# A change to a kernel

A Trainium2 kernel in raw Bass. Each change is traced through the code before it is run; then its result is given, and at the end why.

## The inputs

From the reference program:

~~~python
D_MODEL = 1024
BATCH = 1
SEQ = 256
DEPTH = 2
DEC_BATCH = 8
DEC_SEQ = 1
PAST_LEN = 2048
PAGE_SIZE = 128
N_EVEN = (DEPTH + 1) // 2
N_ODD = DEPTH // 2
MIX_WIDTH = D_MODEL
GLA_HEADS = 4
GLA_VALUE = MIX_WIDTH // 2
GLA_DV = GLA_VALUE // GLA_HEADS
GLA_DK = GLA_DV // 2
GLA_LOWRANK = 16
GATE_NORMALIZER = 16.0
GLA_CHUNK = 64
CONV_CH = MIX_WIDTH - GLA_VALUE
CONV_K = 3
IN0_WIDTHS = (GLA_HEADS * GLA_DK, GLA_HEADS * GLA_DK, GLA_VALUE, GLA_VALUE, GLA_LOWRANK,
              CONV_CH, CONV_CH, CONV_CH)
IN0_DIM = sum(IN0_WIDTHS)
S5_WIDTH = D_MODEL
S5_GROUP = 16
S5_GROUPS = S5_WIDTH // S5_GROUP
S5_STATE = 64
D_FF = 11 * 256
N_EXPERTS = 8
TOP_K = 2
D_FF_EXPERT = 7 * D_MODEL // 2
EPS = 1e-6
kernel_name = "hybrid_gla_shortconv_s5_moe_decode_step"
~~~

The reference program's inputs, by name, type and shape:

~~~text
x_prompt: float32 [1, 256, 1024]
x_sample: float32 [8, 1, 1024]
c_prompt: float32 [1, 1024]
c_sample: float32 [8, 1024]
state_gla: float32 [8, 1, 4, 64, 128]
state_conv: float32 [8, 1, 2, 512]
state_s5_re: float32 [8, 1, 64, 64]
state_s5_im: float32 [8, 1, 64, 64]
w_ada: float32 [2, 1024, 6144]
b_ada: float32 [2, 6144]
g_norm: float32 [2, 4, 1024]
w_in0: float32 [1, 1024, 3088]
w_gate_up: float32 [1, 16, 256]
b_gate_up: float32 [1, 256]
g_head_norm: float32 [1, 128]
w_conv: float32 [1, 3, 512]
w_out0: float32 [1, 1024, 1024]
w_ffn_gate: float32 [1, 1024, 2816]
w_ffn_up: float32 [1, 1024, 2816]
w_ffn_down: float32 [1, 2816, 1024]
w_in1: float32 [1, 1024, 1024]
s5_a_re: float32 [1, 64, 64]
s5_a_im: float32 [1, 64, 64]
s5_log_dt: float32 [1, 64]
s5_b_re: float32 [1, 64, 64, 16]
s5_b_im: float32 [1, 64, 64, 16]
s5_c_re: float32 [1, 64, 16, 64]
s5_c_im: float32 [1, 64, 16, 64]
s5_d: float32 [1, 64, 16]
w_glu: float32 [1, 1024, 2048]
w_router: float32 [1, 1024, 8]
w_exp_gate: float32 [1, 8, 1024, 3584]
w_exp_up: float32 [1, 8, 1024, 3584]
w_exp_down: float32 [1, 8, 3584, 1024]
~~~

## The kernel

This version passes the check below. Parts that the changes do not touch are left out, as marked.

~~~python
from contextlib import ExitStack
import numpy as np
import concourse.bass as bass
from concourse import mybir
ALU = mybir.AluOpType
ACT = mybir.ActivationFunctionType
AX = mybir.AxisListType
F32 = mybir.dt.float32
F32R = mybir.dt.float32r
I32 = mybir.dt.int32
P = 128
D = 1024
KT = D // P
TP = 256
NS = 8
T = TP + NS
NC = 1 + NS
# ... lines 18 to 23 left out
EXPERTS = 8
# ... lines 25 to 28 left out
EPS = 1e-6
# ... lines 30 to 43 left out
TILES, _n = {}, 0
for _name, _count in (("ada0", 12), ("glr", 1), ("in0", N_IN0), ("ada1a", 4), ("gla", H), ("out0", KT),
                      ("ffn", 2 * FT), ("down", KT), ("in1", KT), ("ada1b", 8), ("glu", 2 * KT)):
    TILES[_name] = _n
    _n += _count
GROUPS = [range(i, min(i + 4, FT)) for i in range(0, FT, 4)]
# ... lines 50 to 52 left out
def hybrid_trunk(nc, x_prompt, x_sample, c_prompt, c_sample, state_gla, state_conv, state_s5_re, state_s5_im,
# ... lines 54 to 58 left out
    with ExitStack() as ctx:
        ctx.enter_context(nc.allow_non_contiguous_dma(reason="small vectors and states"))
        def sb(name, shape, dt=F32):
            return ctx.enter_context(nc.sbuf_tensor(name, shape, dt))
        def sem(name):
            return ctx.enter_context(nc.semaphore(name))
        ring = [sb(f"ring{i}", [P, PIECE]) for i in range(RING)]
        w_hi = [sb(f"w_hi{i}", [P, HALF], F32R) for i in range(3)]
        w_lo = [sb(f"w_lo{i}", [P, HALF], F32R) for i in range(3)]
        parts = sb("parts", [P, 2 * KT * T], F32R)
        xT = sb("xT", [P, KT, T])
        hT = sb("hT", [P, KT, T])
        fT = sb("fT", [P, KT, T])
        sq = sb("sq", [P, KT, T])
        rstd = sb("rstd", [P, T])
        modT = [sb(f"modT{i}", [P, 48, NC]) for i in range(2)]
        coefA = [sb(f"coefA{i}", [P, KT, NC]) for i in range(4)]
        coefG = [sb(f"coefG{i}", [P, KT, NC]) for i in range(4)]
        csT = sb("csT", [P, KT, NC])
        vecA = sb("vecA", [P, 96])
        vecB = sb("vecB", [P, 87])
        convT = sb("convT", [P, 4, 2 * NS])
        router_w = sb("router_w", [P, KT, EXPERTS])
        ident = sb("ident", [P, P])
        ones = sb("ones", [P, P])
        mean_d = sb("mean_d", [P, P])
        modrow = sb("modrow", [NC, W])
        half_rows = sb("half_rows", [P, 2])
# ... lines 87 to 92 stand in the diff
        tabi = sb("tabi", [P, 8], I32)
        ARENA = 12608
        arena = sb("arena", [P, ARENA])
        bank = [ctx.enter_context(nc.psum_tensor(f"bank{i}", [P, W], F32)) for i in range(8)]
        row_bank, ms_bank = bank[5], bank[6]
        def tile_bank(n):
            return bank[0 if TILES["ada1b"] <= n < TILES["glu"] else n % 4]
# ... lines 100 to 108 left out
        sq_flat = sq[:, :, :].rearrange("p a b -> p (a b)")
        fT_flat = fT[:, :, :].rearrange("p a b -> p (a b)")
        def bview(ap, shape, *dims):
            for d in dims:
                ap = ap.unsqueeze(d)
            return ap.broadcast_to(shape)
        xrow = view(0, 3, D)
        crow = view(3072, D, rows=NC)
# ... lines 117 to 178 left out
        before = view(9352, P)
# ... lines 180 to 204 left out
        ring_loaded = [sem(f"ring_loaded{i}") for i in range(RING)]
        half_loaded = [sem(f"half_loaded{i}") for i in range(HALVES)]
        c_loaded, vec_loaded, x_loaded, small_loaded, s0_loaded = (
            sem(n) for n in ("c_loaded", "vec_loaded", "x_loaded", "small_loaded", "s0_loaded"))
        consts_ready, v_step, p_step, a_step, t_step = (
# ... lines 210 to 217 stand in the diff
            sem(n) for n in ("tok_full", "tok_copied", "att_full", "att_masked", "ds_full", "s_ready"))
        spread_ready, kv_full, kv_added, mixed_o, mixed_y, conv_u = (
            sem(n) for n in ("spread_ready", "kv_full", "kv_added", "mixed_o", "mixed_y", "conv_u"))
        osq_ready, oms_ready, oinv_ready, orstd_ready = (
            sem(n) for n in ("osq_ready", "oms_ready", "oinv_ready", "orstd_ready"))
        s5_loaded, c_raw_loaded, s5_rows_ready, exp_ready, trig_ready, s5_cols_t, s5_cols = (
            sem(n) for n in ("s5_loaded", "c_raw_loaded", "s5_rows_ready", "exp_ready", "trig_ready", "s5_cols_t",
                             "s5_cols"))
        bb_ready, pads_ready, tr_full, tr_copied = (sem(n) for n in ("bb_ready", "pads_ready", "tr_full", "tr_copied"))
        whole_turns, turn_ready, table_ready, bu_full, bu_used, w_ready, z_ready, xre_ready, xim_ready, y_full, y_used = (
            sem(n) for n in ("whole_turns", "turn_ready", "table_ready", "bu_full", "bu_used", "w_ready", "z_ready",
                             "xre_ready", "xim_ready", "y_full", "y_used"))
        last_copied, gelu_ready, s5_t, s5_out, glu_ready, s5_stored = (
            sem(n) for n in ("last_copied", "gelu_ready", "s5_t", "s5_out", "glu_ready", "s5_stored"))
        logits_full, logits_copied, lg_full, xt_full, xt_copied, moe_consts, lg_ready, sel_ready, pos_full, jobs_ready = (
            sem(n) for n in ("logits_full", "logits_copied", "lg_full", "xt_full", "xt_copied", "moe_consts",
                             "lg_ready", "sel_ready", "pos_full", "jobs_ready"))
        first_half_used, hi_ready, lo_ready = (sem(n) for n in ("first_half_used", "hi_ready", "lo_ready"))
        gath_full, xg_hi_ready, xg_lo_ready, gate_full, up_full, g_ready, h_act_ready, ht_full, ht_hi_ready, ht_lo_ready, down_done = (
            sem(n) for n in ("gath_full", "xg_hi_ready", "xg_lo_ready", "gate_full", "up_full", "g_ready", "h_act_ready",
                             "ht_full", "ht_hi_ready", "ht_lo_ready", "down_done"))
        y_ready, pick_ready, pickw_ready, spread_full, spread_copied, back_full, back_added = (
            sem(n) for n in ("y_ready", "pick_ready", "pickw_ready", "spread_full", "spread_copied",
                             "back_full", "back_added"))
        outs_t, outs_copied, y_stored = sem("outs_t"), sem("outs_copied"), sem("y_stored")
        hid_ready, out_done = sem("hid_ready"), sem("out_done")
# ... lines 244 to 307 left out
                    body(k + EXPERTS)
            return more + EXPERTS
# ... lines 310 to 315 stand in the diff
                sp.dma_start(slot(i), src).then_inc(ring_loaded[i % RING], 16)
            def load(j, h, e, first=False):
                if not first:
                    sp.wait_ge(lo_ready, half_count(j, h - HALVES))
                elif h < 2 * RING:
                    sp.wait_ge(acc_full, used[NPIECES - RING + h // 2])
                else:
                    sp.wait_ge(xt_full, 6)
                kind, c = kinds[h // 2]
                if kind == "down":
                    at = W * c + W // 2 * (h % 2)
                    rows = w_exp_down[0].rearrange("e f n -> (e f) n")[bass.ds(e * FFE + at, W // 2), :]
                    src = rows.rearrange("(k p) n -> p k n", p=P)
                else:
# ... lines 330 to 332 left out
                    src = rows.rearrange("(k p) n -> p k n", p=P)
                to = half_ring[h % HALVES].rearrange("p (k n) -> p k n", n=D if kind == "down" else W)
                sp.dma_start(to, src).then_inc(half_loaded[h % HALVES], 16)
            def job(j, e, after):
# ... lines 337 to 346 left out
            sp.wait_ge(jobs_ready, 2)
# ... lines 348 to 350 left out
            after = expert_of(0)
# ... lines 352 to 356 left out
            njobs = more + EXPERTS
            end = sp.snap(loaded_count(njobs, 0))
            for b in range(3):
                for h in range(3 * b, min(3 * b + 3, HALVES)):
                    sp.wait_ge(half_loaded[h], end)
                sp.wait_ge(outs_copied, 2 * b + 2)
                if b < 2:
                    sp.dma_start(y_prompt[0, P * b:P * b + P, :], x_tok[:, b, :]).then_inc(y_stored, 16)
                else:
                    sp.dma_start(y_sample[:, 0, :], x_tok[0:NS, b, :]).then_inc(y_stored, 16)
            sp.wait_ge(y_stored, 48)
        @block.gpsimd
        def _(pool):
            count = [0]
            def step(ins):
                count[0] += 1
                ins.then_inc(p_step, 1)
                pool.wait_ge(p_step, count[0])
            step(pool.memset(ident[:, :], 0.0))
            pool.affine_select(out=ident[:, :], in_=ident[:, :], compare_op=ALU.not_equal, fill=1.0, base=0,
                               pattern=[[-1, P]], channel_multiplier=1).then_inc(consts_ready, 1)
# ... lines 378 to 383 stand in the diff
            step(pool.affine_select(out=attn_mask, in_=attn_mask, compare_op=ALU.is_ge, fill=0.0, base=0,
                                    pattern=[[1, P]], channel_multiplier=-1))
# ... lines 386 to 404 left out
            pool.wait_ge(acc_free, TILES["in0"] + N_IN0)
# ... lines 406 to 436 left out
            for i, src in enumerate((s5_a_re, s5_a_im)):
                pool.dma_start(s5_rows[:, i, :], src[0].rearrange("(t g) p -> t (g p)", g=2)).then_inc(s5_loaded, 16)
            pool.dma_start(log_dt[:, 0:2], s5_log_dt[0].rearrange("(t g) -> t g", g=2)).then_inc(s5_loaded, 16)
            for i, src in enumerate((s5_b_re, s5_b_im)):
                pool.dma_start(b_raw[:, i, :].rearrange("q (t i) -> q t i", i=16),
                               src[0].rearrange("(t g) p i -> (g p) t i", g=2)).then_inc(s5_loaded, 16)
            for i, src in enumerate((state_s5_re, state_s5_im)):
                pool.dma_start(s_rows[:, i, :].rearrange("q (h n) -> q h n", h=2),
                               src.rearrange("(h s) n (t g) p -> (s n t) h (g p)", h=2, g=2)).then_inc(s5_loaded, 16)
# ... lines 446 to 448 left out
            for i, src in enumerate((s5_c_re, s5_c_im)):
                pool.dma_start(c_raw[:, i, :].rearrange("q (k p) -> q k p", p=64),
                               src[0].rearrange("(k g) i p -> (g i) k p", g=8)).then_inc(c_raw_loaded, 16)
            pool.wait_ge(c_raw_loaded, 32)
            pool.wait_ge(bb_ready, 1)
            pool.wait_ge(acc_full, TILES["down"] + KT)
# ... lines 455 to 490 left out
            pool.wait_ge(glu_ready, KT)
# ... lines 492 to 505 left out
            pool.affine_select(out=valid[:, 2:3], in_=valid[:, 2:3], compare_op=ALU.is_gt, fill=0.0, base=NS,
# ... lines 507 to 512 left out
        def _(act):
            count = [0]
            tile = [0]
            norms = [0]
            def step(ins):
# ... lines 518 to 525 stand in the diff
                            (66, w_conv.rearrange("l j (t p) -> (l j t) p", p=P)),
                            (78, g_head_norm),
                            (79, s5_d.rearrange("l (t g) i -> (l t) (g i)", g=8))):
                act.dma_start(rawB[at:at + src.shape[0], :], src).then_inc(vec_loaded, 16)
            act.dma_start(conv_rows, state_conv.rearrange("s n j c -> (s n j) c")).then_inc(vec_loaded, 16)
            act.dma_start(xrow[:, 0:2, :], x_prompt[0].rearrange("(b p) d -> p b d", p=P)).then_inc(x_loaded, 16)
            act.dma_start(xrow[0:NS, 2, :], x_sample[:, 0, :]).then_inc(x_loaded, 16)
            def evac(out, func=ACT.Copy, rows=P, n=T, **more):
                act.wait_ge(acc_full, tile[0] + 1)
                act.activation(out, tile_bank(tile[0])[0:rows, 0:n], func, **more).then_inc(acc_free, 1)
                tile[0] += 1
            def ada(i):
# ... lines 538 to 548 stand in the diff
                act.wait_ge(xre_ready, j + 1)
                act.wait_ge(xim_ready, j + 1)
                act.activation(s_last[:, :, j], xri[j % 3][:, :, TP - 1], ACT.Copy)
                act.activation(s_out[:, :, :, j], xri[j % 3][:, :, TP:T], ACT.Copy).then_inc(last_copied, 1)
            act.wait_ge(start_t, 1)
            act.activation(csT[:, :, :].rearrange("p k c -> p (k c)"), bank[4][:, 0:KT * NC], ACT.Silu)\
# ... lines 555 to 562 stand in the diff
                    evac(pT[:, t, :], scale=0.125)
                elif OG <= t < CH_H:
                    evac(pT[:, t, :], ACT.Silu)
                else:
                    evac(pT[:, t, :])
            for a in range(2):
                act.wait_ge(z_full, a + 1)
                act.activation(e_pos[:, a, :], bank[6 + a][:, 0:T], ACT.Identity, bias=vecB[:, 64 + a:65 + a])\
# ... lines 571 to 573 left out
            step(act.activation(e_neg, e_neg, ACT.Exp, scale=-1.0))
            act.activation(e_neg, e_neg, ACT.Ln, bias=1.0).then_inc(gate_parts, 1)
            act.wait_ge(b_ready, 1)
            act.activation(e_pos, b_cum, ACT.Exp, scale=1.0 / 16)
            act.activation(e_neg, b_cum, ACT.Exp, scale=-1.0 / 16)
            act.wait_ge(b_ready, 2)
            act.activation(e_dec, e_dec, ACT.Exp, scale=1.0 / 16).then_inc(exps_ready, 1)
            for i in range(4):
                ada(12 + i)
            for h in range(H):
                evac(oT[:, h, :])
            act.wait_ge(acc_free, TILES["gla"] + H)
            act.activation(sq_flat[:, 0:H * T], oT.rearrange("p h t -> p (h t)"), ACT.Square).then_inc(osq_ready, 1)
            act.wait_ge(oinv_ready, 1)
            act.activation(head_rstd, head_rstd, ACT.Sqrt).then_inc(orstd_ready, 1)
# ... lines 589 to 599 stand in the diff
                        act.wait_ge(hid_ready, t - 3)
                    evac(silu_g[:, t % 4, :], ACT.Silu)
                for t in group:
                    evac(up_c[:, t % 4, :])
                if 8 in group:
# ... lines 605 to 609 left out
                    act.activation(R("sin"), R("turns"), ACT.Sin, scale=TWO_PI)
                    step(act.activation(R("cos"), R("turns"), ACT.Abs))
# ... lines 612 to 622 stand in the diff
                act.wait_ge(tr_full, 3 * k + n + 1)
                if n == 0:
# ... lines 625 to 628 left out
            def whole(j):
                if j >= 2:
                    act.wait_ge(table_ready, j - 1)
                step(act.activation(turn[j % 2], steps_t, ACT.Identity, scale=cols[:, 5, j:j + 1], bias=magic[:, :]))
                act.activation(turn[j % 2], turn[j % 2], ACT.Identity, bias=minus_magic[:, :])\
                    .then_inc(whole_turns, 1)
            def table(j):
# ... lines 636 to 638 left out
                    act.wait_ge(xim_ready, j - 2)
                tb = tables[j % 3]
# ... lines 641 to 647 stand in the diff
            for n in range(3):
                copy(0, n)
# ... lines 650 to 653 left out
            for j in range(S5T):
# ... lines 655 to 662 left out
                if j % 4 == 3:
                    ada(16 + j // 4)
# ... lines 665 to 667 left out
            act.activation(hT[:, :, :], hT[:, :, :], ACT.Gelu_apprx_tanh).then_inc(gelu_ready, 1)
# ... lines 669 to 676 left out
            for group in (range(0, 4), range(4, 8)):
                for t in group:
                    evac(fT[:, t, :])
                for t in group:
# ... lines 681 to 690 stand in the diff
                rows = P if n < 4 else NS
                act.wait_ge(xt_full, n + 1)
# ... lines 693 to 706 left out
            def job(j):
                act.activation(act_table[:, :], half_pi[:, :], ACT.Silu)
# ... lines 709 to 711 left out
                for m, (kind, c) in enumerate(kinds):
# ... lines 713 to 724 left out
                            ht_hi(c - 1)
                    if (kind, c) == ("down", NCHK - 2):
# ... lines 727 to 734 stand in the diff
            norms = [0]
            def step(ins):
                count[0] += 1
                ins.then_inc(v_step, 1)
                dve.wait_ge(v_step, count[0])
            def mod_rows(i):
                l, j = divmod(i, 12)
                dve.wait_ge(row_t, i + 1)
                rows = row_bank[:, 36 * (i % 2):36 * (i % 2) + 36].rearrange("p (t c) -> p t c", c=NC)
                b = vecA[:, 48 * l + 4 * j:48 * l + 4 * j + 4]
                dve.tensor_tensor(modT[l][:, 4 * j:4 * j + 4, :], rows, bview(b, [P, 4, NC], 2), ALU.add)\
                    .then_inc(mod_ready, 1)
            def coefs(l, part, which):
                g = [bview(vecB[:, (4 * l + 2 * part + j) * KT:(4 * l + 2 * part + j + 1) * KT], [P, KT, NC], 2)
                     for j in range(2)]
                at = 24 * part
                if which == "pre":
                    step(dve.scalar_tensor_tensor(out=coefA[2 * l + part][:, :, :], in0=modT[l][:, at + 8:at + 16, :],
                                                  scalar=1.0, in1=g[0], op0=ALU.add, op1=ALU.mult))
                else:
                    step(dve.tensor_tensor(coefG[2 * l + part][:, :, :], modT[l][:, at + 16:at + 24, :], g[1],
# ... lines 756 to 793 stand in the diff
                coefs(0, part, "pre")
                coefs(0, part, "post")
# ... lines 796 to 816 left out
            dve.tensor_copy(vs_tok, bank[4][0:NS, :]).then_inc(tok_copied, 1)
            mod_rows(12)
            dve.wait_ge(tok_full, 4)
            dve.tensor_copy(ks_tok, bank[6][0:NS, 0:256]).then_inc(tok_copied, 1)
# ... lines 821 to 823 left out
            for b in range(2):
                dve.wait_ge(att_full, b + 1)
                dve.tensor_tensor(attn[:, b, :].rearrange("p (h i) -> p h i", i=P),
                                  bank[6 + b][:, :].rearrange("p (h i) -> p h i", i=P),
                                  bview(attn_mask, [P, H, P], 1), ALU.mult).then_inc(att_masked, 1)
            for c in range(NCH):
                src = bank[(4, 6, 7, 4)[c]]
# ... lines 831 to 849 left out
            for h in range(H):
# ... lines 851 to 853 left out
                dve.tensor_tensor(spread_v[:, h % 2, :, :], bview(vs_tok[:, P * h:P * h + P], [NS, NS, P], 1),
                                  bview(ident[0:NS, 0:NS], [NS, NS, P], 2), ALU.mult).then_inc(spread_ready, 1)
                for u in range(2):
# ... lines 857 to 859 left out
                    part = s0[rows, 4 * u:4 * u + 4, h // 2, :]
                    dve.tensor_tensor(part, part, bank[(6, 7, 4)[n % 3]][rows, :].rearrange("p (s v) -> p s v", v=P),
                                      ALU.add).then_inc(kv_added, 1)
            dve.wait_ge(oms_ready, 1)
            for h in range(H):
                src = bank[5][:, 128:128 + T] if h == 3 else bank[(6, 7, 4)[h]][:, 0:T]
                ins = dve.tensor_scalar(head_rstd[:, h, :], src, 1.0 / P, EPS, ALU.mult, ALU.add)
            step(ins)
            dve.reciprocal(head_rstd, head_rstd).then_inc(oinv_ready, 1)
            dve.wait_ge(orstd_ready, 1)
            step(dve.tensor_tensor(oT, oT, head_rstd, ALU.mult))
# ... lines 871 to 877 stand in the diff
            def prepare(part):
                V = dve
                if part == 0:
                    V.wait_ge(exp_ready, 1)
                    dt = bview(log_dt[:, 2:4], [S5T, 2, 64], 2)
# ... lines 883 to 893 left out
                    step(V.reciprocal(R("den"), R("den")))
# ... lines 895 to 908 left out
            for t in range(FT):
                group = GROUPS[t // 4]
                dve.wait_ge(acc_free, TILES["ffn"] + group[0] + len(group) + t + 1)
# ... lines 912 to 919 left out
            f = [bview(cols[:, 3 + i, :], [P, S5T, 16], 2) for i in range(2)]
# ... lines 921 to 930 left out
            ab = [bview(cols[:, 1 + i, :], [P, NS, S5T], 1) for i in range(2)]
# ... lines 932 to 936 left out
            dve.tensor_tensor(s_in[:, 0, :, :], s_in[:, 0, :, :], s_out[:, 0, :, :], ALU.subtract)
            dve.tensor_tensor(s_in[:, 1, :, :], s_in[:, 1, :, :], s_out[:, 1, :, :], ALU.add).then_inc(s5_cols, 1)
# ... lines 939 to 945 stand in the diff
                dve.wait_ge(whole_turns, j + 1)
                t = turn[j % 2]
# ... lines 948 to 978 left out
            def s5_y(k):
                dve.wait_ge(y_full, 4 * k + 4)
                dve.scalar_tensor_tensor(out=hT[:, k, :], in0=uT[:, k, :], scalar=vecB[:, 79 + k:80 + k],
                                         in1=bank[6][:, 0:T], op0=ALU.mult, op1=ALU.add).then_inc(y_used, 1)
            rest(0)
            rest(1)
# ... lines 985 to 998 stand in the diff
            mod_rows(22)
            mod_rows(23)
# ... lines 1001 to 1003 left out
            coefs(1, 1, "post")
            for t in range(KT):
# ... lines 1006 to 1012 stand in the diff
            dve.wait_ge(lg_full, 1)
            dve.tensor_copy(lg[:, 0:2, :], bank[7][:, 0:16].rearrange("q (b e) -> q b e", e=EXPERTS))
            step(dve.tensor_copy(lg[0:NS, 2, :], bank[7][0:NS, 16:24]))
            by_e = lambda x: x.rearrange("q (b e) f -> q b e f", e=EXPERTS)
            mine, other = bview(lg, [P, 3, EXPERTS, EXPERTS], 3), bview(lg, [P, 3, EXPERTS, EXPERTS], 2)
# ... lines 1018 to 1020 left out
            dve.tensor_tensor(ex, lg, bview(m_tok, [P, 3, EXPERTS], 2), ALU.subtract).then_inc(lg_ready, 1)
            step(dve.tensor_tensor(by_e(cmp_b), by_e(cmp_b), bview(earlier, [P, 3, EXPERTS, EXPERTS], 1), ALU.mult))
# ... lines 1023 to 1027 left out
            step(dve.tensor_tensor(sel, sel, bview(valid, [P, 3, EXPERTS], 2), ALU.mult))
            dve.tensor_reduce(d_tok, comb, AX.X, ALU.add).then_inc(sel_ready, 1)
            dve.wait_ge(sel_ready, 1)
            step(dve.reciprocal(d_tok, d_tok))
            step(dve.tensor_tensor(d_tok, d_tok, valid, ALU.mult))
            step(dve.tensor_tensor(comb, comb, bview(d_tok, [P, 3, EXPERTS], 2), ALU.mult))
# ... lines 1034 to 1077 left out
            def back(j, pair):
                for k in range(2 * pair, 2 * pair + 2):
                    dve.wait_ge(back_full, KT * j + k + 1)
                    dve.tensor_tensor(fT[:, k, :], fT[:, k, :], bank[7 - k % 2][:, 0:T], ALU.add).then_inc(back_added, 1)
# ... lines 1082 to 1113 left out
            njobs = for_jobs(dve, job)
# ... lines 1115 to 1123 left out
        def _(pe):
            tile = [0]
            piece = [0]
            norms = [0]
            def mm(out, lhsT, rhs, start, stop):
                return pe.matmul(out, lhsT, rhs, start=start, stop=stop, skip_group_check=True)
            count = [0]
            def step(ins):
                count[0] += 1
                ins.then_inc(t_step, 1)
                pe.wait_ge(t_step, count[0])
            def next_tile():
                n = tile[0]
                if TILES["ada1b"] <= n <= TILES["glu"]:
                    pe.wait_ge(acc_free, n)
                elif n >= 4:
                    pe.wait_ge(acc_free, n - 3)
                tile[0] += 1
                return tile_bank(n)
# ... lines 1143 to 1147 left out
            def product(out, w, c, src, kts, first, last):
                for j, k in enumerate(kts):
                    ins = mm(out, w[:, j, c:c + P], src[:, k, :], first and j == 0, last and j == len(kts) - 1)
                return ins
            def ada_part(w, out, ks):
                for k in ks:
                    ins = mm(out[0:NC, :], csT[:, k, :], w[:, k, :], k == 0, k == KT - 1)
                if k == KT - 1:
                    ins.then_inc(acc_full, 1)
            def ada(i):
                ada_part(next_piece(), next_tile(), range(KT))
            def ada_rows(i):
                l_tile = (TILES["ada0"] + i) if i < 12 else (TILES["ada1a"] + i - 12 if i < 16 else TILES["ada1b"] + i - 16)
                pe.wait_ge(acc_free, l_tile + 1)
                if i:
                    pe.wait_ge(mod_ready, i)
                for q in range(4):
# ... lines 1165 to 1187 stand in the diff
            for k in range(4):
# ... lines 1189 to 1216 stand in the diff
            for a in range(2):
                mm(bank[6 + a][:, 0:T], gate_up_w[:, P * a:P * a + P], pT[0:LOWRANK, GLR, :], True, True)\
# ... lines 1219 to 1224 left out
            for h in range(H):
                ins = pe.transpose(bank[4][0:NS, P * h:P * h + P], pT[:, V + h, TP:T], ident[:, :])
            ins.then_inc(tok_full, 1)
            for i in range(2):
                ada(12 + i)
            ada_rows(12)
            pe.wait_ge(tok_copied, 1)
            for a in range(2):
                ins = pe.transpose(bank[6][0:NS, P * a:P * a + P], pT[:, K_ + a, TP:T], ident[:, :])
# ... lines 1234 to 1265 left out
            for n in range(2 * H):
# ... lines 1267 to 1272 left out
                mm(bank[(6, 7, 4)[n % 3]][:, :], ks_tok[:, P * (h // 2):P * (h // 2) + P],
                   spread_v[:, h % 2, 4 * u:4 * u + 4, :].rearrange("p s v -> p (s v)"), True, True).then_inc(kv_full, 1)
            pe.wait_ge(kv_added, 2 * H)
            for h in range(H):
                out = next_tile()
                rows, a = slice(64 * (h % 2), 64 * (h % 2) + 64), h // 2
                for b in range(2):
                    mm(out[:, P * b:P * b + P], v_tok[:, b, P * h:P * h + P], attn[:, b, P * h:P * h + P], b == 0, False)
                for c in range(1, NCH):
                    mm(out[:, CH * c:CH * c + CH], s_chunk[rows, c - 1, a, :], pT[rows, Q + a, CH * c:CH * c + CH],
                       False, False)
                for s in range(NS):
                    ins = mm(out[:, TP + s:TP + s + 1], s0[rows, s, a, :], pT[rows, Q + a, TP + s:TP + s + 1],
                             False, s == NS - 1)
                ins.then_inc(acc_full, 1)
            pe.wait_ge(osq_ready, 1)
            for h in range(H):
                out = bank[5][:, 128:128 + T] if h == 3 else bank[(6, 7, 4)[h]][:, 0:T]
                ins = mm(out, ones[:, :], sq_flat[:, T * h:T * h + T], True, True)
# ... lines 1292 to 1306 stand in the diff
                        ins = pe.transpose(bank[7][:, S5T * i:S5T * i + S5T], s5_rows[:, ROWS.index(name), :],
                                           ident[0:S5T, 0:S5T])
# ... lines 1309 to 1314 left out
            for i in range(4):
                outs = [next_tile()[:, 0:T] for _ in range(2)]
                for half in range(2):
# ... lines 1318 to 1320 left out
                        pe.wait_ge(hid_ready, kts[-1] + 1)
                    for j, out in enumerate(outs):
# ... lines 1323 to 1332 stand in the diff
                    pe.wait_ge(tr_copied, 3 * k + n)
                src = bb_pad.rearrange("q a b -> q (a b)") if n == 0 else c_pad[:, n - 1, :]
                for i in range(2 if n == 0 else 4):
                    ins = pe.transpose(bank[7][:, P * i:P * i + P], src[:, P * i:P * i + P], ident[:, :])
                ins.then_inc(tr_full, 1)
            def bu(j):
# ... lines 1339 to 1344 left out
                for i in range(2):
                    ins = mm(bank[1 + 2 * (j % 2) + i][:, 0:T], bbt[rows, k % 2, i, :], uT[rows, k, :], True, True)
# ... lines 1347 to 1359 left out
            pe.wait_ge(acc_free, TILES["in1"] + KT)
# ... lines 1361 to 1363 left out
            for j in range(S5T + 2):
# ... lines 1365 to 1370 left out
                if j < S5T:
                    if j % 4 == 0:
                        ada_w, ada_out = next_piece(), next_tile()
                    ada_part(ada_w, ada_out, range(2 * (j % 4), 2 * (j % 4) + 2))
                    if j % 4 == 2 and j > 4:
                        ada_rows(15 + j // 4)
            ada_rows(23)
# ... lines 1378 to 1388 left out
            pe.wait_ge(gelu_ready, 1)
            pe.wait_ge(s5_out, 2)
# ... lines 1391 to 1398 stand in the diff
                b, cols_ = n // 2, slice(P * (n // 2), min(P * (n // 2) + P, T))
                rows = cols_.stop - cols_.start
                for q in range(4):
                    ins = pe.transpose(bank[n % 4][0:rows, P * q:P * q + P], src[:, 4 * (n % 2) + q, cols_], ident[:, :])
                ins.then_inc(full, 1)
            for n in range(4):
                token_rows(hT, n, xt_full)
            pe.wait_ge(logits_copied, 1)
            for b in range(3):
                rows = P if b < 2 else NS
# ... lines 1409 to 1411 left out
            for n in range(4, 6):
                pe.wait_ge(xt_copied, n - 3)
                token_rows(hT, n, xt_full)
            pe.wait_ge(sel_ready, 1)
            for b in range(3):
                out = bank[7][:, EXPERTS * b:EXPERTS * b + EXPERTS]
                for a in range(b + 1):
                    mm(out, (before if a == b else ones[:, :]), sel[:, a, :], a == 0, a == b)
# ... lines 1420 to 1431 left out
            def back(j, pair):
                for k in range(2 * pair, 2 * pair + 2):
                    if k >= 2:
                        pe.wait_ge(back_added, KT * j + k - 1)
                    mm(bank[7 - k % 2][:, 0:T], y_job[:, k // 4, P * (k % 4):P * (k % 4) + P], spread, True, True)\
                        .then_inc(back_full, 1)
            def job(j):
# ... lines 1439 to 1460 left out
                def down(c):
# ... lines 1462 to 1477 left out
                for c in range(1, NCHK):
# ... lines 1479 to 1481 left out
                    if c == 1:
                        pe.wait_ge(back_added, KT * j + KT)
                    turn_h(c - 1)
                    hidden("up", c, up_full)
                    down(c - 1)
                    if c == 3:
                        pe.wait_ge(pickw_ready, j + 1)
                        for b in range(3):
                            rows = P if b < 2 else NS
# ... lines 1491 to 1496 left out
                down(NCHK - 1)
# ... lines 1498 to 1500 left out
            njobs = for_jobs(pe, job)
            pe.wait_ge(xg_lo_ready, 2 * njobs + 2)
            pe.wait_ge(y_ready, njobs)
            for pair in range(KT // 2):
# ... lines 1505 to 1512 stand in the diff
_INS = ["x_prompt", "x_sample", "c_prompt", "c_sample", "state_gla", "state_conv", "state_s5_re", "state_s5_im",
        "w_ada", "b_ada", "g_norm", "w_in0", "w_gate_up", "b_gate_up", "g_head_norm", "w_conv", "w_out0",
        "w_ffn_gate", "w_ffn_up", "w_ffn_down", "w_in1", "s5_a_re", "s5_a_im", "s5_log_dt", "s5_b_re", "s5_b_im",
        "s5_c_re", "s5_c_im", "s5_d", "w_glu", "w_router", "w_exp_gate", "w_exp_up", "w_exp_down"]
_OUTS = [((1, TP, D), "float32"), ((NS, 1, D), "float32"), ((1, 1, 4, 64, 128), "float32"),
         ((1, 1, 2, 512), "float32"), ((1, 1, 64, 64), "float32"), ((1, 1, 64, 64), "float32"),
         ((NS, 1, 4, 64, 128), "float32"), ((NS, 1, 2, 512), "float32"), ((NS, 1, 64, 64), "float32"),
         ((NS, 1, 64, 64), "float32")]
# ... lines 1521 to 1537 left out
~~~

## The check

Each version is built for the chip and then run in the instruction-level simulator with its race detector on. The run must end, and the outputs must be finite and agree with the reference within bounds. A version can fail by a data race, a semaphore race, a deadlock, NaN or inf, wrong values, a read of memory that it has not written, or a refusal by the build. The simulator fills memory that was never written with NaN and refuses most reads of bytes that still belong to an earlier tile.

## Change 1, to the kernel above

~~~diff
--- before.py
+++ after.py
@@ -87,6 +87,7 @@
         group_rows = sb("group_rows", [P, 8])
         minus_group_rows = sb("minus_group_rows", [P, 8])
         half_pi = sb("half_pi", [P, 1])
+        eps = sb("eps", [P, 1])
         act_table = sb("act_table", [P, 1])
         magic = sb("magic", [P, 1])
         minus_magic = sb("minus_magic", [P, 1])
@@ -210,8 +211,8 @@
             sem(n) for n in ("consts_ready", "v_step", "p_step", "a_step", "t_step"))
         start_t, start_copied, cs_ready = (sem(n) for n in ("start_t", "start_copied", "cs_ready"))
         acc_full, acc_free, row_t, mod_ready = (sem(n) for n in ("acc_full", "acc_free", "row_t", "mod_ready"))
-        sq_ready, ms_ready, inv_ready, rstd_ready, h_ready, x_ready = (
-            sem(n) for n in ("sq_ready", "ms_ready", "inv_ready", "rstd_ready", "h_ready", "x_ready"))
+        sq_ready, ms_ready, root_ready, scaled_ready, h_ready, x_ready = (
+            sem(n) for n in ("sq_ready", "ms_ready", "root_ready", "scaled_ready", "h_ready", "x_ready"))
         z_full, z_copied, gate_parts, b_ready, exps_ready, kd_ready, qk_ready = (
             sem(n) for n in ("z_full", "z_copied", "gate_parts", "b_ready", "exps_ready", "kd_ready", "qk_ready"))
         tok_full, tok_copied, att_full, att_masked, ds_full, s_ready = (
@@ -310,6 +311,8 @@
         block = ctx.enter_context(nc.Block())
         @block.sync
         def _(sp):
+            sp.dma_start(crow[0:1, :], c_prompt).then_inc(c_loaded, 16)
+            sp.dma_start(crow[1:NC, :], c_sample).then_inc(c_loaded, 16)
             for i, (src, k, n) in enumerate(pieces):
                 if i >= RING:
                     sp.wait_ge(acc_full, used[i - RING])
@@ -378,6 +381,7 @@
             pool.memset(ones[:, :], 1.0)
             pool.memset(mean_d[:, :], 1.0 / D)
             pool.memset(half_pi[:, :], HALF_PI)
+            pool.memset(eps[:, :], EPS)
             pool.memset(magic[:, :], MAGIC)
             pool.memset(minus_magic[:, :], -MAGIC).then_inc(consts_ready, 1)
             step(pool.memset(attn_mask, 1.0))
@@ -518,8 +522,6 @@
                 count[0] += 1
                 ins.then_inc(a_step, 1)
                 act.wait_ge(a_step, count[0])
-            act.dma_start(crow[0:1, :], c_prompt).then_inc(c_loaded, 16)
-            act.dma_start(crow[1:NC, :], c_sample).then_inc(c_loaded, 16)
             act.dma_start(rawA, b_ada.rearrange("l (t p) -> (l t) p", p=P)).then_inc(vec_loaded, 16)
             for at, src in ((0, g_norm.rearrange("l j (t p) -> (l j t) p", p=P)),
                             (64, b_gate_up.rearrange("l (t p) -> (l t) p", p=P)),
@@ -538,11 +540,27 @@
                 if i:
                     act.wait_ge(row_t, i)
                 evac(modrow[:, :], rows=NC, n=W)
-            def norm(src):
-                act.activation(sq[:, :, :], src[:, :, :], ACT.Square).then_inc(sq_ready, 1)
+            def square(k, src):
+                act.activation(sq[:, k, :], src, ACT.Square).then_inc(sq_ready, 1)
+            def evac_f(k):
+                act.wait_ge(acc_full, tile[0] + 1)
+                square(k, tile_bank(tile[0])[:, 0:T])
+                evac(fT[:, k, :])
+            def root():
+                act.activation(act_table[:, :], half_pi[:, :], ACT.Sqrt)
+                act.wait_ge(ms_ready, norms[0] + 1)
+                act.activation(rstd[:, :], ms_bank[:, 0:T], ACT.Sqrt, bias=eps[:, :]).then_inc(root_ready, 1)
                 norms[0] += 1
-                act.wait_ge(inv_ready, norms[0])
-                act.activation(rstd[:, :], rstd[:, :], ACT.Sqrt).then_inc(rstd_ready, 1)
+            def squares_of_x(n):
+                for k in range(KT):
+                    act.wait_ge(x_ready, KT * n + k + 1)
+                    square(k, xT[:, k, :])
+            def affine(l, part, n):
+                A, B = coefA[2 * l + part], modT[l][:, 24 * part:24 * part + 8, :]
+                for k in range(KT):
+                    act.wait_ge(scaled_ready, KT * n + k + 1)
+                    act.activation(hT[:, k, 0:TP], sq[:, k, 0:TP], ACT.Identity, scale=A[:, k, 0:1],
+                                   bias=B[:, k, 0:1]).then_inc(h_ready, 1)
             def R(name):
                 return s5_rows[:, ROWS.index(name), :]
             def last_states(j):
@@ -555,8 +573,12 @@
                 .then_inc(cs_ready, 1)
             for i in range(12):
                 ada(i)
-            act.wait_ge(x_ready, 1)
-            norm(xT)
+                if i == 6:
+                    for k in range(KT):
+                        act.wait_ge(start_copied, k + 2)
+                        square(k, xT[:, k, :])
+            root()
+            affine(0, 0, 0)
             evac(pT[0:LOWRANK, GLR, :], rows=LOWRANK)
             for t in range(N_IN0):
                 if t < K_:
@@ -589,11 +611,11 @@
             act.wait_ge(kv_added, 2 * H)
             act.wait_ge(out_done, 16 * 12)
             for t in range(KT):
-                evac(fT[:, t, :])
-            act.wait_ge(acc_free, TILES["out0"] + KT)
-            norm(fT)
-            act.wait_ge(x_ready, 2)
-            norm(xT)
+                evac_f(t)
+            root()
+            squares_of_x(0)
+            root()
+            affine(0, 1, 1)
             for group in GROUPS:
                 for t in group:
                     if t >= 4:
@@ -612,11 +634,11 @@
                     act.activation(R("cos"), R("cos"), ACT.Sin, scale=-TWO_PI, bias=half_pi[0:S5T, :])\
                         .then_inc(trig_ready, 1)
             for t in range(KT):
-                evac(fT[:, t, :])
-            act.wait_ge(acc_free, TILES["down"] + KT)
-            norm(fT)
-            act.wait_ge(x_ready, 3)
-            norm(xT)
+                evac_f(t)
+            root()
+            squares_of_x(1)
+            root()
+            affine(1, 0, 2)
             for t in range(KT):
                 evac(uT[:, t, :])
             def copy(k, n):
@@ -641,7 +663,6 @@
                 step(act.activation(tb[:, 0, :], turn[j % 2], ACT.Abs))
                 act.activation(tb[:, 0, :], tb[:, 0, :], ACT.Sin, scale=-TWO_PI, bias=half_pi[:, :])
                 act.activation(tb[:, 1, :], turn[j % 2], ACT.Sin, scale=TWO_PI).then_inc(table_ready, 1)
-            act.wait_ge(h_ready, 3)
             act.wait_ge(s5_cols, 1)
             act.wait_ge(consts_ready, 5)
             act.wait_ge(s5_cols, 2)
@@ -681,10 +702,13 @@
                     if t >= 4:
                         act.wait_ge(glu_ready, t - 3)
                     evac(zg_sig[:, t % 4, :], ACT.Sigmoid)
-            act.wait_ge(glu_ready, KT)
-            norm(fT)
-            act.wait_ge(x_ready, 4)
-            norm(xT)
+                for t in group:
+                    act.wait_ge(glu_ready, t + 1)
+                    square(t, fT[:, t, :])
+            root()
+            squares_of_x(2)
+            root()
+            affine(1, 1, 3)
             act.wait_ge(logits_full, 1)
             act.activation(logits_t, bank[7][0:EXPERTS, 0:T], ACT.Copy).then_inc(logits_copied, 1)
             for n in range(6):
@@ -727,8 +751,10 @@
                         ht_hi(NCHK - 1)
                         xg_hi(j + 1)
             njobs = for_jobs(act, job)
-            act.wait_ge(back_added, KT * njobs + KT)
-            norm(fT)
+            for k in range(KT):
+                act.wait_ge(back_added, KT * njobs + k + 1)
+                square(k, fT[:, k, :])
+            root()
         @block.vector
         def _(dve):
             count = [0]
@@ -756,38 +782,46 @@
                                            ALU.mult))
             def inverse():
                 norms[0] += 1
-                dve.wait_ge(ms_ready, norms[0])
-                step(dve.tensor_scalar(rstd[:, :], ms_bank[:, 0:T], EPS, None, ALU.add))
-                dve.reciprocal(rstd[:, :], rstd[:, :]).then_inc(inv_ready, 1)
-                dve.wait_ge(rstd_ready, norms[0])
+                dve.wait_ge(root_ready, norms[0])
+                step(dve.reciprocal(rstd[:, :], rstd[:, :]))
+            wide_rstd = bview(rstd[:, TP:T], [P, KT, NS], 1)
             def pre(l, part):
                 inverse()
                 A, B = coefA[2 * l + part], modT[l][:, 24 * part:24 * part + 8, :]
-                step(dve.tensor_tensor(sq[:, :, :], xT[:, :, :], bview(rstd[:, :], [P, KT, T], 1), ALU.mult))
+                step(dve.tensor_tensor(sq[:, :, TP:T], xT[:, :, TP:T], wide_rstd, ALU.mult))
+                step(dve.tensor_tensor(sq[:, :, TP:T], sq[:, :, TP:T], A[:, :, 1:NC], ALU.mult))
+                dve.tensor_tensor(hT[:, :, TP:T], sq[:, :, TP:T], B[:, :, 1:NC], ALU.add)
                 for k in range(KT):
-                    dve.tensor_scalar(hT[:, k, 0:TP], sq[:, k, 0:TP], A[:, k, 0:1], B[:, k, 0:1], ALU.mult, ALU.add)
-                step(dve.tensor_tensor(hT[:, :, TP:T], sq[:, :, TP:T], A[:, :, 1:NC], ALU.mult))
-                dve.tensor_tensor(hT[:, :, TP:T], hT[:, :, TP:T], B[:, :, 1:NC], ALU.add).then_inc(h_ready, 1)
+                    dve.tensor_tensor(sq[:, k, 0:TP], xT[:, k, 0:TP], rstd[:, 0:TP], ALU.mult).then_inc(scaled_ready, 1)
             def post(l, part):
                 inverse()
                 G = coefG[2 * l + part]
-                step(dve.tensor_tensor(sq[:, :, :], fT[:, :, :], bview(rstd[:, :], [P, KT, T], 1), ALU.mult))
+                step(dve.tensor_tensor(sq[:, :, TP:T], fT[:, :, TP:T], wide_rstd, ALU.mult))
+                step(dve.tensor_tensor(sq[:, :, TP:T], sq[:, :, TP:T], G[:, :, 1:NC], ALU.mult))
+                dve.tensor_tensor(xT[:, :, TP:T], xT[:, :, TP:T], sq[:, :, TP:T], ALU.add)
+                def scaled(k):
+                    count[0] += 1
+                    dve.tensor_tensor(sq[:, k, 0:TP], fT[:, k, 0:TP], rstd[:, 0:TP], ALU.mult).then_inc(v_step, 1)
+                    return count[0]
+                done = scaled(0)
                 for k in range(KT):
+                    after = scaled(k + 1) if k + 1 < KT else None
+                    dve.wait_ge(v_step, done)
                     dve.scalar_tensor_tensor(out=xT[:, k, 0:TP], in0=sq[:, k, 0:TP], scalar=G[:, k, 0:1],
-                                             in1=xT[:, k, 0:TP], op0=ALU.mult, op1=ALU.add)
-                step(dve.tensor_tensor(sq[:, :, TP:T], sq[:, :, TP:T], G[:, :, 1:NC], ALU.mult))
-                dve.tensor_tensor(xT[:, :, TP:T], xT[:, :, TP:T], sq[:, :, TP:T], ALU.add).then_inc(x_ready, 1)
+                                             in1=xT[:, k, 0:TP], op0=ALU.mult, op1=ALU.add).then_inc(x_ready, 1)
+                    done = after
             dve.wait_ge(start_t, 2)
             dve.tensor_copy(vecA[:, :], bank[7][:, 96:192])
             dve.tensor_copy(vecB[:, :], bank[7][:, 192:279])
             dve.tensor_copy(convT[:, :, :].rearrange("p k r -> p (k r)"), bank[7][:, 288:352]).then_inc(start_copied, 1)
+            dve.wait_ge(start_copied, 1)
+            for i in range(4):
+                mod_rows(i)
             for k in range(KT):
                 dve.wait_ge(start_t, 3 + k)
                 ins = dve.tensor_copy(xT[:, k, :], bank[(6, 4)[k % 2]][:, 0:T])
                 ins.then_inc(start_copied, 1)
-            dve.wait_ge(start_copied, 1 + KT)
-            dve.engine_nop().then_inc(x_ready, 1)
-            for i in range(12):
+            for i in range(4, 12):
                 mod_rows(i)
             dve.wait_ge(mod_ready, 12)
             for part in range(2):
@@ -871,7 +905,6 @@
             dve.scalar_tensor_tensor(out=hT[:, 0:H, :], in0=oT, scalar=vecB[:, 78:79], in1=pT[:, OG:OG + 4, :],
                                      op0=ALU.mult, op1=ALU.mult).then_inc(mixed_o, 1)
             post(0, 0)
-            dve.wait_ge(x_ready, 2)
             pre(0, 1)
             def R(name):
                 return s5_rows[:, ROWS.index(name), :]
@@ -939,7 +972,6 @@
             post(0, 1)
             dve.wait_ge(mod_ready, 16)
             coefs(1, 0, "pre")
-            dve.wait_ge(x_ready, 3)
             pre(1, 0)
             dve.wait_ge(s5_cols, 2)
             def rest(j):
@@ -985,14 +1017,14 @@
             for j in range(S5T + 1):
                 if j < S5T:
                     turn_back(j)
+                if j >= 6 and j % 4 == 2:
+                    s5_y(j // 4 - 1)
                 if j:
                     scans(j - 1)
                 if j + 2 < S5T:
                     rest(j + 2)
                 if j:
                     rotate_im(j - 1)
-                if j >= 6 and j % 4 == 2:
-                    s5_y(j // 4 - 1)
                 if j % 4 == 1 and j >= 9:
                     mod_rows(14 + j // 4)
             s5_y(KT - 1)
@@ -1006,7 +1038,6 @@
                 dve.wait_ge(acc_free, TILES["glu"] + 4 * (t // 4) + 4 + t + 1)
                 dve.tensor_tensor(fT[:, t, :], fT[:, t, :], zg_sig[:, t % 4, :], ALU.mult).then_inc(glu_ready, 1)
             post(1, 0)
-            dve.wait_ge(x_ready, 4)
             pre(1, 1)
             dve.memset(fT[:, :, :], 0.0)
             dve.wait_ge(moe_consts, 1)
@@ -1165,23 +1196,33 @@
                     at = 36 * (i % 2) + NC * q
                     ins = pe.transpose(row_bank[:, at:at + NC], modrow[:, P * q:P * q + P], ident[0:NC, 0:NC])
                 ins.then_inc(row_t, 1)
-            def mean_square():
-                norms[0] += 1
-                pe.wait_ge(sq_ready, norms[0])
-                for k in range(KT):
+            def mean_square(ks=range(KT)):
+                for k in ks:
+                    pe.wait_ge(sq_ready, KT * norms[0] + k + 1)
                     ins = mm(ms_bank[:, 0:T], mean_d[:, :], sq[:, k, :], k == 0, k == KT - 1)
-                ins.then_inc(ms_ready, 1)
-            def dense(tiles, src, n_k=KT):
+                if KT - 1 in ks:
+                    ins.then_inc(ms_ready, 1)
+                    norms[0] += 1
+            def dense(tiles, src, sublayer=None, squares=False):
                 for t in range(tiles):
                     if t % 4 == 0:
                         w = next_piece()
-                    ins = product(next_tile()[:, 0:T], w, P * (t % 4), src, range(n_k), True, True)
+                    out = next_tile()[:, 0:T]
+                    for k in range(KT):
+                        if t == 0 and sublayer is not None:
+                            pe.wait_ge(h_ready, KT * sublayer + k + 1)
+                        ins = mm(out, w[:, k, P * (t % 4):P * (t % 4) + P], src[:, k, :], k == 0, k == KT - 1)
                     ins.then_inc(acc_full, 1)
+                    if squares and t:
+                        mean_square([t - 1])
             pe.wait_ge(consts_ready, 2)
             pe.wait_ge(c_loaded, 32)
             for k in range(KT):
                 ins = pe.transpose(bank[4][:, NC * k:NC * k + NC], crow[:, P * k:P * k + P], ident[0:NC, 0:NC])
             ins.then_inc(start_t, 1)
+            pe.wait_ge(cs_ready, 1)
+            ada(0)
+            ada(1)
             pe.wait_ge(vec_loaded, 16 * 7)
             pe.transpose(bank[7][:, 96:192], rawA, ident[0:96, 0:96])
             pe.transpose(bank[7][:, 192:279], rawB, ident[0:87, 0:87])
@@ -1189,28 +1230,29 @@
                 ins = pe.transpose(bank[7][:, 288 + 16 * k:304 + 16 * k], conv_rows[:, P * k:P * k + P],
                                    ident[0:16, 0:16])
             ins.then_inc(start_t, 1)
+            ada_rows(0)
+            for i in range(2, 5):
+                ada(i)
+                ada_rows(i - 1)
             pe.wait_ge(x_loaded, 32)
             for k in range(KT):
                 if k >= 2:
                     pe.wait_ge(start_copied, k)
-                if k == 1:
-                    pe.wait_ge(cs_ready, 1)
                 out = bank[(6, 4)[k % 2]]
                 for b in range(2):
                     pe.transpose(out[:, P * b:P * b + P], xrow[:, b, P * k:P * k + P], ident[:, :])
                 pe.transpose(out[:, TP:T], xrow[0:NS, 2, P * k:P * k + P], ident[0:NS, 0:NS]).then_inc(start_t, 1)
-            pe.wait_ge(cs_ready, 1)
-            for i in range(12):
+            for i in range(5, 12):
                 ada(i)
-                if i:
-                    ada_rows(i - 1)
+                ada_rows(i - 1)
+                if i == 9:
+                    pe.wait_ge(start_copied, 1 + KT)
+                    mean_square()
             ada_rows(11)
-            pe.wait_ge(start_copied, 1 + KT)
-            mean_square()
-            pe.wait_ge(h_ready, 1)
             pe.wait_ge(small_loaded, 48)
             out = next_tile()
             for k in range(KT):
+                pe.wait_ge(h_ready, k + 1)
                 ins = mm(out[0:LOWRANK, 0:T], glr_w[:, k, :], hT[:, k, :], k == 0, k == KT - 1)
             ins.then_inc(acc_full, 1)
             dense(N_IN0, hT)
@@ -1292,15 +1334,19 @@
             ins.then_inc(oms_ready, 1)
             pe.wait_ge(mixed_o, 1)
             pe.wait_ge(mixed_y, 1)
-            dense(KT, hT)
+            dense(KT, hT, squares=True)
+            mean_square([KT - 1])
             mean_square()
-            mean_square()
-            pe.wait_ge(h_ready, 2)
             for group in GROUPS:
                 for _ in ("gate", "up"):
                     w = next_piece()
                     for t in group:
-                        product(next_tile()[:, 0:T], w, P * (t % 4), hT, range(KT), True, True).then_inc(acc_full, 1)
+                        out = next_tile()[:, 0:T]
+                        for k in range(KT):
+                            if t == 0:
+                                pe.wait_ge(h_ready, KT + k + 1)
+                            ins = mm(out, w[:, k, P * (t % 4):P * (t % 4) + P], hT[:, k, :], k == 0, k == KT - 1)
+                        ins.then_inc(acc_full, 1)
                 if 16 in group:
                     pe.wait_ge(s5_rows_ready, 3)
                     for i, name in enumerate(("mag", "abre", "abim", "fre", "fim", "turns", "hi", "lo")):
@@ -1323,10 +1369,11 @@
                         ins = product(out, w, P * j, hid, kts, half == 0, half == 1)
                         if half == 1:
                             ins.then_inc(acc_full, 1)
+                if i:
+                    mean_square([2 * i - 2, 2 * i - 1])
+            mean_square([KT - 2, KT - 1])
             mean_square()
-            mean_square()
-            pe.wait_ge(h_ready, 3)
-            dense(KT, hT)
+            dense(KT, hT, sublayer=2)
             def tr(k, n):
                 pe.wait_ge(pads_ready, k + 1)
                 if k or n:
@@ -1391,8 +1438,8 @@
             dense(2 * KT, hT)
             mean_square()
             mean_square()
-            pe.wait_ge(h_ready, 4)
             for k in range(KT):
+                pe.wait_ge(h_ready, 3 * KT + k + 1)
                 ins = mm(bank[7][0:EXPERTS, 0:T], router_w[:, k, :], hT[:, k, :], k == 0, k == KT - 1)
             ins.then_inc(logits_full, 1)
             def token_rows(src, n, full):
@@ -1505,8 +1552,8 @@
                 back(njobs, pair)
             pe.wait_ge(back_added, KT * njobs + KT)
             mean_square()
-            pe.wait_ge(x_ready, 5)
             for n in range(6):
+                pe.wait_ge(x_ready, 3 * KT + 4 * (n % 2) + 4)
                 if n >= 4:
                     pe.wait_ge(outs_copied, n - 3)
                 token_rows(xT, n, outs_t)
~~~

### Trace

1. Hunks in order.
 - New `eps` [P,1] in SBUF, filled by a Pool memset. `inv_ready`/`rstd_ready` become `root_ready`/`scaled_ready`.
 - The two `crow` DMAs move from `act` to `sp`.
 - ACT: `norm` is replaced by `square`, `evac_f`, `root`, `squares_of_x` and `affine`. They touch `sq`, `rstd`, `fT`, `hT`, `act_table` and bank 6.
 - ACT call sites: squares of `xT` after ada 6, then four sublayers and the tail. `act.wait_ge(h_ready, 3)` goes.
 - DVE: `inverse`, `pre` and `post` are rewritten. `x_ready` and `scaled_ready` count 8 per sublayer. The four first `mod_rows` precede the `xT` copies, and `s5_y` moves ahead of `scans`.
 - PE: `mean_square(ks)`, `dense(..., sublayer, squares)`, reordered start, finer waits on `h_ready`, `sq_ready`, `x_ready`.

2. Start, PE against ACT and DVE. PE issues `start_t` 1, waits `cs_ready` 1 (ACT's Silu follows `start_t` 1), then runs ada(0) and ada(1). `start_t` reaches 2, which releases DVE's vector copies. `ada_rows(0)` needs `acc_free` 1, given by ACT's first evac with no `row_t` wait. Loop i=2: ada(2), ada_rows(1) needs `acc_free` 2 and `mod_ready` 1. ACT's evac 1 needs `row_t` 1, and DVE's mod_rows(0) needs the same; both are present. At i=4, ada(4) needs `acc_free` 1, and ada_rows(3) needs `mod_ready` 3. DVE runs exactly mod_rows 0..3 before the copies, so no cycle arises here.

3. The `xT` transposes. k=0 writes bank 6, k=1 bank 4. Is Silu's read of bank 4 finished? `pe.wait_ge(cs_ready, 1)` now stands earlier and covers it. k=2 waits `start_copied` 2, meaning convT plus copy 0; k=7 waits 7, meaning copy 5. Both match.

4. Squares at i==6. ACT's ada(6) needs `row_t` 6, from ada_rows(5), which PE issues after ada(6) in its i=6 trip. ada_rows(5) needs `mod_ready` 5, from mod_rows(4) after all copies. ACT then waits `start_copied` k+2: 2 for k=0, 9 for k=7. PE reaches `mean_square()` at i=9 after ada_rows(8), which needs `acc_free` 9. ACT's evacs 7 and 8 follow the squares and need `row_t` 7 and 8, from ada_rows(6) and (7). No cycle is present. `start_copied` 9 guards bank 6 against DVE's last read.

5. `eps` and `half_pi`. The eps memset sits before the one with `consts_ready` 2 on the same Pool queue, over the same partitions per core. PE waits `consts_ready` 2 before `start_t` 1, and ACT waited `start_t` 1. So the dummy Sqrt and the biased Sqrt both read written bytes. ACT reads PSUM bank 6 with a [P,1] bias, which is a legal operand. Growth is a few bytes per partition.

6. Values. The old form was sqrt(1/(ms+eps)). The new one is 1/sqrt(ms+eps), with the reciprocal in `step` before any use of `rstd`. The result is the same. `affine` computes A*sq+B with per-partition pointers, as the old `tensor_scalar` did. `wide_rstd` is [P,8] unsqueezed to [P,8,8], matching `sq[:, :, TP:T]` and `A[:, :, 1:NC]`.

7. Counts across norms. `mean_square` waits 8*norms+k+1. Norms: x; out0 f, x; down f, x; glu f, x; final f. That is eight, so `sq_ready` ends at 64. ACT makes eight sets and eight roots; DVE calls `inverse` eight times (four pre, four post). Partial calls: out0 uses [0]..[6] inside `dense`, then [7]. Down uses [0,1],[2,3],[4,5], then [6,7]. Only the call holding 7 bumps `norms`, so the base stays fixed within a set.

8. `post`. Step waits precede the TP:T chain; the last xT TP:T add is unwaited. scaled(0) writes only `sq` columns 0:TP, so it does not touch what that add reads. scaled(k) returns its count. With k=0, scaled(1) is issued, then `wait_ge(v_step, done)` covers scaled(0); for k=7 `after` is None and the wait covers scaled(7). `count` stays equal to the increments, so later `step` calls agree. The read-after-write through SBUF has its semaphore.

9. Does `squares_of_x` overwrite `sq` while DVE still needs it? x_ready k+1 comes from the stt that reads sq[:,k]. DVE meanwhile writes sq[:,k+1] or reads other k. PE's read of the previous squares ended before `ms_ready`, hence before `root_ready` and before DVE's post. For xT's TP:T columns, that add is earlier on DVE's strict FIFO than the increment.

10. `rstd` overwrite. The next root follows either the affine (scaled_ready at 8n+8) or squares_of_x (x_ready at 8n+8), so all DVE reads of `rstd` are over. `pre`'s reads of xT written by `post` are ordered through x_ready, sq_ready, ms_ready and root_ready, which replaces the removed `dve.wait_ge(x_ready, ...)`.

11. hT. DVE writes TP:T before scaled_ready 1 in queue order; ACT writes 0:TP and increments `h_ready`. PE waits k+1, 8+k+1, 16+k+1 and 24+k+1 for sublayers 0 to 3. In `dense` and FFN only t==0 waits, but it covers all eight. Previous PE readers of hT come before the x mean_square in program order. The later DVE `mixed_o` write follows `orstd_ready` from ACT, after its affine.

12. `evac_f`. Square reads the tile bank, then evac reads it and gives `acc_free`, both on ACT's FIFO, so PE cannot reuse the bank early. In `dense`, tile t is issued before `mean_square([t-1])`; that needs only ACT's square of t-1. In down, acc_full comes at half 1, after every hid wait. The ms bank is 6, outside tile banks 0..3. The prior DVE read of bank 6 for `head_rstd` is closed by `mixed_o`.

13. GLU. Group 0: evac fT tiles 0..3, zg tiles 4..7, then `glu_ready` 1..4 and squares. DVE's t=0 waits 5 evacs, t=3 waits 8, t=4 waits 13; all reachable without group 1's squares. PE does not wait on squares until all 16 tiles are issued. Whether `zg_sig` shares bytes with `sq` is in left-out lines.

14. `s5_y` earlier. At j=6, s5_y(0) wants `y_full` 4, for tiles 0..3; rotate_im(4) is already issued. At j=30, s5_y(6) wants 28, tiles 24..27; rotate_im(28) is issued. PE's loop runs to S5T+2, which suggests a lag of two: y(27) at trip 29. Its trip 28 needs ACT's ada in trip 27, and ada_rows(21) at trip 26 needs mod_rows(20), done at DVE j=25. Nothing printed waits on work behind the moved call; bu and y waits are left out.

15. Tail. ACT squares k at back_added 8*njobs+k+1; DVE adds in k order. PE's token rows n even need x_ready 28 (k 0..3), n odd 32, matching `4*(n%2)+q`. Columns TP:T were written before any of these. Whether `y_job` or `spread` overlaps `sq` stands in left-out lines.

16. Weighing. No printed line gives a failure. The riskiest new access is ACT rewriting `sq[:,k,:]` while DVE is still in `post`, closed by `.then_inc(x_ready, 1)` on the instruction that last reads that slice. Residual risk lies in unseen aliases of `sq` and unseen S5 waits. The forecast is a pass.

Verdict before the run: it passes the check (chance of passing: 82 in 100).

### Result

The version passed the check.

## Why change 1 passed

A near version deadlocked:

~~~text
DeadlockException: Deadlock detected!
simulate(): machine quiescent with 63 timeline(s) still parked — deadlock:
  core 0 I-1073: parked on SemWait { wait: SyncWait { sync_type: semaphore, id: 124, ant_name: Some("acc_free"), wait_mode: sem_ge_imm, wait_value: Some(37), wait_reg: None }, receive_overhead_ns: 35 }
  core 0 I-1462: parked on SemWait { wait: SyncWait { sync_type: semaphore, id: 125, ant_name: Some("row_t"), wait_mode: sem_ge_imm, wait_value: Some(2), wait_reg: None }, receive_overhead_ns: 4 }
[cut]
~~~

From that version to this one:

~~~diff
--- before.py
+++ after.py
@@ -815,9 +815,12 @@
             dve.tensor_copy(vecB[:, :], bank[7][:, 192:279])
             dve.tensor_copy(convT[:, :, :].rearrange("p k r -> p (k r)"), bank[7][:, 288:352]).then_inc(start_copied, 1)
+            dve.wait_ge(start_copied, 1)
+            for i in range(4):
+                mod_rows(i)
             for k in range(KT):
                 dve.wait_ge(start_t, 3 + k)
                 ins = dve.tensor_copy(xT[:, k, :], bank[(6, 4)[k % 2]][:, 0:T])
                 ins.then_inc(start_copied, 1)
-            for i in range(12):
+            for i in range(4, 12):
                 mod_rows(i)
             dve.wait_ge(mod_ready, 12)
~~~

The place most easily broken is the reordered start. PE now runs `ada_rows(i - 1)` for i = 2, 3, 4 before it issues the `xT` transposes. `ada_rows(1)` waits `mod_ready` 1, and only DVE's `mod_rows(0)` gives that. DVE's `xT` copy 0 waits `start_t` 3, which PE gives only after those trips. The lines that hold are `for i in range(4): mod_rows(i)` ahead of the copies. They need `row_t` 1 to 4, which `ada_rows(0)` to `ada_rows(3)` supply. `ada_rows(4)`, needing `mod_ready` 4, comes after the transposes.

The near version had all twelve `mod_rows` after the copies. DVE then waits `start_t` 3, PE waits `mod_ready` 1, and `row_t` stays at 1. The message shows a wait for `row_t` 2, likely ACT's `ada(2)`. The wait for `acc_free` 37 is likely Pool's `TILES["in0"] + N_IN0` (12 + 1 + 24), a consequence. The PE and DVE waits are not among the lines shown and follow from the code. In the kernel before the change, PE issued every `xT` transpose before its first `ada`, so DVE's order was harmless.

The rule comes from the code: each engine's waits block its own stream, so an increment that PE asks for must not be queued on DVE behind a wait that PE satisfies later.

On a chip. No chip run of this version is shown, and a pass in the simulator leaves that open.

The trace in hindsight. The forecast was right. Step 2 decided it: it ran PE's trips and set `mod_ready` 3 for `ada_rows(3)` against "exactly mod_rows 0..3 before the copies".

Step 9 is false in "DVE meanwhile writes sq[:,k+1]". `scaled(k + 1)` is issued before the `scalar_tensor_tensor` of k, so the write that follows its increment is `sq[:,k+2]`; slice k is still safe.

Step 16 ranks the `sq` rewrite as riskiest; the near version's run points to the start order instead.

Steps 13, 14 and 15 left doubts on unseen lines: `zg_sig`, `y_job` or `spread` sharing bytes with `sq`, and the bu and y waits. The passing run settles these for the checker only. Other counts recompute correctly, such as `sq_ready` 64.

To carry over. When one engine's work is moved ahead of transfers that a second engine consumes, list the second engine's waits in its own program order and check that each increment the first engine now needs earlier is not queued behind a wait that the first engine satisfies later.
